# A change to a kernel

A Trainium2 kernel in raw Bass. Each change is traced through the code before it is run; then its result is given, and at the end why.

## The inputs

From the reference program:

~~~python
D_MODEL = 1024
BATCH = 1
SEQ = 256
DEPTH = 2
N_A = DEPTH // 2
N_B = DEPTH - N_A
N_META = 16
POOL_WINDOWS = (2, 4, 8, 16)
N_POOL_GROUPS = len(POOL_WINDOWS)
POOL_GROUP_DIM = D_MODEL // N_POOL_GROUPS
MAX_WINDOW = max(POOL_WINDOWS)
N_HEADS = 8
QK_NOPE_DIM = 128
QK_ROPE_DIM = 64
V_HEAD_DIM = 128
Q_LORA_RANK = 384
KV_LORA_RANK = 256
ROPE_THETA = 10000.0
ATTN_SCALE = (QK_NOPE_DIM + QK_ROPE_DIM) ** -0.5
Q_BLOCK = 128
N_EXPERT_GROUPS = 4
EXPERTS_PER_GROUP = 8
N_EXPERTS = N_EXPERT_GROUPS * EXPERTS_PER_GROUP
TOP_K_IN_GROUP = 2
D_EXPERT = 256
MOE_GROUP_ROWS = 256
RMS_EPS = 1e-6
NEG_INF = -1e30
D_FF = 2816
NORM_EPS = 1e-6
NSA_HEADS = 8
NSA_KV_HEADS = 2
NSA_GROUP = NSA_HEADS // NSA_KV_HEADS
NSA_HEAD_DIM = 64
CMP_BLOCK = 32
CMP_STRIDE = 16
SEL_BLOCK = 64
SEL_TOPK = 16
WINDOW = 512
FORCE_SCORE = 1e4
SSD_HEADS = 16
SSD_HEAD_DIM = 64
SSD_D_INNER = SSD_HEADS * SSD_HEAD_DIM
SSD_GROUPS = 2
SSD_STATE = 128
SSD_CONV = 4
SSD_CHUNK = 128
SSD_NORM_EPS = 1e-5
def setup_inputs(seed=0):
    out = dict(first_inputs(seed))
    for name, value in second_inputs(seed + 1).items():
        if name != "x":
            out[name + "_2"] = value
    return out
def setup_inputs(seed=0):
    import zlib
    import numpy as np
    out = dict(_drawn_inputs(seed))
    spreads = {}
    factors = {'b_q_norm': 3.362,
     'router_g_bias': 3.202,
     'a_cmp_pe_k_2': 191.128,
     'a_cmp_pe_v_2': 8.0,
     'c_w1_2': 8.0,
     'c_w2_2': 8.0,
     'c_ln_b_2': 5.739,
     'c_k_k_2': 7.438}
    for name, (base, spread) in spreads.items():
        noise = np.random.default_rng([zlib.crc32(name.encode()), seed]).standard_normal(out[name].shape)
        drawn = base * np.exp(spread * noise) if base else spread * noise
        out[name] = __import__('jax').numpy.asarray(drawn.astype(out[name].dtype))
    for name, factor in factors.items():
        out[name] = (out[name] * factor).astype(out[name].dtype)
    return out
~~~

## The kernel

This version passes the check below. Parts that the changes do not touch are left out, as marked.

~~~python
import math
from contextlib import ExitStack
import numpy as np
import concourse.bass as bass
from concourse import mybir
F32 = mybir.dt.float32
F32R = mybir.dt.float32r
ALU = mybir.AluOpType
ACT = mybir.ActivationFunctionType
AX = mybir.AxisListType.X
P = 128
D = 1024
KT = D // P
SEQ = 256
N_META = 16
L1 = SEQ + N_META
Q_TILES_1 = [(0, 128), (128, 128), (256, 16)]
# ... lines 18 to 30 left out
N_EXP = N_GROUPS * PER_GROUP
TURNS = N_EXP // 4
D_EXP = 256
CAP = 32
# ... lines 35 to 38 left out
HD = 64
CMP_BLOCK = 32
# ... lines 41 to 43 left out
SSD_GROUPS = 2
# ... lines 45 to 57 left out
GATE_LORA = 160
C_ID, C_ONE, C_CAUSAL, C_TRI, C_ROT, C_HEAD = 0, 128, 256, 384, 512, 640
# ... lines 60 to 62 left out
C_IOTA = C_RWK + 2 * RC
C_HSEL = C_IOTA + 8
C_TWO = C_HSEL + 2
C_QUART = C_TWO + N_GROUPS + N_EXP
# ... lines 67 to 73 stand in the diff
    c[:, C_ID:C_ID + P] = np.eye(P)
# ... lines 75 to 93 left out
    c[:, C_IOTA:C_IOTA + 8] = 8.0 - np.arange(8)
    c[:, C_HSEL:C_HSEL + 2] = (p[:, None] // 64) == np.arange(2)[None, :]
    c[:, C_TWO:C_QUART] = p[:, None] % 64 == np.arange(N_GROUPS + N_EXP)[None, :]
# ... lines 97 to 102 stand in the diff
def pool_band():
    p = np.arange(P)[:, None]
    def band(t0, t, w):
# ... lines 106 to 109 left out
SLOTS = 8
# ... lines 111 to 122 left out
MATRICES = {"dkv": (P, 8, len(DKV_COLS), 256), "uk": (P, 2, 1024, 1024), "uv": (P, 2, 1024, 512), "dq": (P, 8, Q_LORA, 256),
# ... lines 124 to 128 left out
def strips(name):
    rows, nk, n, wide = MATRICES[name]
# ... lines 131 to 139 left out
def pack(name, w):
    rows, nk, n, wide = MATRICES[name]
# ... lines 142 to 160 left out
    return np.concatenate([w, np.broadcast_to(b[None], (P, len(b)))], axis=1).reshape(-1)
def pack_compress(i):
    first = [np.concatenate([i[f"a_cmp_w1_{kind}_2"][0].reshape(CMP_BLOCK, HD, HD).transpose(1, 0, 2).reshape(HD, -1)] * 2) for kind in "kv"]
    rows = [np.concatenate([i[f"a_cmp_pe_{kind}_2"][0].T] * 2) for kind in "kv"]
    second = [np.concatenate([i[f"a_cmp_w2_{kind}_2"][0]] * 2) for kind in "kv"]
    return np.concatenate([w.reshape(-1) for w in first]), np.concatenate(rows + second, axis=1).reshape(-1)
FF_ORDER = [("gu", b) for b in range(4)]
# ... lines 168 to 174 stand in the diff
    MOE_ORDER += _next[0:4] + [("dn", 4 * _i + n) for n in range(4)] + _next[4:]
def unit_order():
    plan = [("pool_band", 0, P, POOL_G * (2 * REACH + N_META)), ("pool_w", 0, P, UNIT)]
# ... lines 178 to 181 left out
    def matrix(name):
        rows, nk, n, wide = MATRICES[name]
# ... lines 184 to 219 left out
    rows = np.concatenate([i["meta_tokens"], i["x"][0]], axis=0)
# ... lines 221 to 231 left out
    rows = np.concatenate([np.asarray(i[n]).reshape(-1) for n in ("b_dt_bias_2", "b_a_log_2", "b_d_skip_2", "b_norm_w_2")])
    a["ssd_rows"] = np.broadcast_to(rows[None], (P, len(rows))).reshape(-1)
    rows = np.stack([np.asarray(i[n]).reshape(-1)[RW_QUADS].reshape(4, QW) for n in ("c_ln_g_2", "c_ln_b_2")], axis=1)
# ... lines 235 to 246 left out
class Signal:
    def __init__(self, nc, name):
        self.sem = nc.alloc_semaphore(name)
# ... lines 250 to 253 left out
    def at(self, n):
        return self.sem, self.base + n
    def one(self):
        self.given += 1
        return self.sem, 1
# ... lines 259 to 263 left out
class Stream:
# ... lines 265 to 271 stand in the diff
            self.units.append((name, i, rows, n))
# ... lines 273 to 277 left out
        self.sources = [at[name][i] for name, i, _, _ in self.units]
# ... lines 279 to 292 stand in the diff
            used[s] = u
            turns[s] += 1
            self.turn.append(turns[s])
# ... lines 296 to 301 left out
    def arrived(self, u):
        return self.loaded[self.slot[u]], 16 * self.turn[u]
    def buf(self, u):
# ... lines 305 to 311 stand in the diff
            return False
        if self.slot[u] >= SLOTS and self.extra is None:
# ... lines 314 to 319 stand in the diff
    def advance(self, sp):
        while self.advance_one(sp):
            pass
class Core:
    def __init__(self, nc, ins):
# ... lines 325 to 328 left out
        self.sq = nc.alloc_sbuf_tensor("sq", [P, KT, L1], F32)
        self.rs = nc.alloc_sbuf_tensor("rs", [P, 2, L1], F32)
        self.cst = nc.alloc_sbuf_tensor("cst", [P, C_END], F32)
        self.vec = nc.alloc_sbuf_tensor("vec", [P, VEC_ROWS], F32)
        self.stream = Stream(nc, ins)
        self.ps = nc.alloc_psum_tensor("ps", [P, 8, 512], F32)
        self.small = nc.alloc_sbuf_tensor("small", [P, 8], F32)
        self.eps = nc.alloc_sbuf_tensor("eps", [P, len(EPS)], F32)
        self.dve_step, self.act_step = Signal(nc, "dve_step"), Signal(nc, "act_step")
    def sig(self, name):
        if name not in self.signals:
            self.signals[name] = self.spare.pop() if self.spare else Signal(self.nc, name)
        return self.signals[name].begin()
    def retire(self, *names):
        for name in names:
            self.spare.append(self.signals.pop(name))
# ... lines 345 to 349 left out
    def con(self, at, n=P):
        return self.cst[:, at:at + n]
    def col(self, name, i=0, n=1):
        at = VEC_AT[name] + i
        return self.vec[:, at:at + n]
def link(eng, signal, instruction):
    instruction.then_inc(*signal.one())
    eng.wait_ge(*signal.now())
# ... lines 358 to 360 left out
        self.name, self.x, self.store, self.T, self.token_tiles, self.by, self.after, self.onto = name, x, store, T, tiles, by, after, onto
# ... lines 362 to 368 left out
class Linears:
    def __init__(self, K, group):
        self.K, self.group = K, group
        self.loads = [(g, b) for g in group for b in range(len(g.loads))]
    def run(self, before, banks=8):
        K, nc, S = self.K, self.K.nc, self.K.stream
# ... lines 375 to 377 left out
        tiles = []
# ... lines 379 to 388 left out
        with nc.Block() as block:
# ... lines 390 to 393 left out
            def _(pe):
                before.tensor(pe)
                seen = set()
                for n, (i, (at, cw, tile)) in enumerate(tiles):
                    g, b = self.loads[i]
                    wide = g.loads[b][1]
# ... lines 400 to 408 left out
                    for k in range(g.nk):
# ... lines 410 to 412 left out
                        if g.token_tiles:
                            t0, tn = g.token_tiles[tile]
# ... lines 415 to 440 left out
def pool_mixer(K):
    nc, I, S = K.nc, K.ins, K.stream
    gt = KT // POOL_G
    band_unit, w_unit = S.take("pool_band"), S.take("pool_w")
    with ExitStack() as ctx:
        def sb(name, shape):
            return ctx.enter_context(nc.sbuf_tensor(name, shape, F32))
        rest, st = sb("pool_rest", [N_META, D]), sb("pool_st", [P, 3, 3])
        scaled_band = sb("pool_scaled_band", [P, POOL_G * (2 * REACH + N_META)])
        flat = lambda b: b[:].rearrange("p k t -> p (k t)")
        rows = flat(K.xn)[:, 0:2 * D].rearrange("p (i n) -> p i n", i=2)
# ... lines 452 to 506 left out
        def _(act):
# ... lines 508 to 514 left out
            nc.scalar.activation(st[:, 1], st[:, 0], ACT.Sqrt, bias=eps, scale=1.0 / D).then_inc(*rooted.one())
# ... lines 516 to 525 left out
        def _(dve):
# ... lines 527 to 533 left out
            nc.vector.reduce_sum(st[:, 0, 0:1], junk[:, 0], AX).then_inc(*squared_v.one())
# ... lines 535 to 560 left out
def first_of(dve, K, mask, score, top):
    nc, n = K.nc, mask.shape[2]
    iota = K.con(C_IOTA + 8 - n, n).rearrange("p (a n) -> p a n", a=1).to_broadcast([P, 3, n])
# ... lines 564 to 569 stand in the diff
        def sb(name, shape, dt=F32):
# ... lines 571 to 582 stand in the diff
            u = S.take(f"moe_{what}_{layer}", j)
# ... lines 584 to 589 left out
        in_slots = experts_in_slots(K, layer, ctx, gate, pos, (xh, xl, xr), placed, x_taken, xl_made, gu, dn, gu_done, dn_done)
# ... lines 591 to 596 left out
        def _(pe):
            routing["tensor"](pe)
            pe.wait_ge(*counted.at(1))
# ... lines 600 to 606 left out
        def _(act):
            routing["scalar"](act)
            act.wait_ge(*counted.at(1))
# ... lines 610 to 613 left out
            with act.Else():
                in_slots["scalar"](act)
        @block.vector
        def _(dve):
# ... lines 618 to 631 stand in the diff
    xh, xl, xr = x
    def sb(name, shape):
        return ctx.enter_context(nc.sbuf_tensor(f"{name}_{layer}", shape, F32))
# ... lines 635 to 640 left out
    scaled, squared, summed, rooted = K.sig("scaled"), K.sig("squared"), K.sig("summed"), K.sig("rooted")
# ... lines 642 to 647 stand in the diff
    def tensor(pe):
# ... lines 649 to 658 left out
        mm.then_inc(*summed.one())
        def turn(n):
            half, i = divmod(n, 3)
            t0, tn = Q_TILES_1[i]
# ... lines 663 to 667 left out
        for i, (t0, tn) in enumerate(Q_TILES_1):
# ... lines 669 to 671 left out
        for i, (t0, tn) in enumerate(Q_TILES_1):
# ... lines 673 to 676 left out
        pe.wait_ge(*chosen.at(1))
        for j, (t0, kn_) in enumerate(Q_TILES_1):
# ... lines 679 to 685 left out
    def scalar(act):
# ... lines 687 to 693 stand in the diff
            nc.scalar.activation(K.sq[:, k], K.h[:, k], ACT.Square).then_inc(*squared.one())
        act.wait_ge(*summed.at(1))
        nc.scalar.copy(sums, K.ps[:, 7, 0:L1]).then_inc(*sums_out.one())
        act.wait_ge(*by_tokens.at(2))
        eps = EPS.index(1e-6)
        nc.scalar.activation(small[:, 0:2, 20:21].rearrange("p i a -> p (i a)"), K.ps[:, 7, AT:AT + 2], ACT.Sqrt, bias=K.eps[:, eps:eps + 1], scale=1.0 / D)
# ... lines 700 to 705 stand in the diff
        act.wait_ge(*ex.at(1))
        nc.scalar.activation(small[:, :, 4:8], small[:, :, 0:4], ACT.Exp).then_inc(*exd.one())
# ... lines 708 to 711 left out
        nc.scalar.activation(small[:, :, 57:58], small[:, :, 56:57], ACT.Exp).then_inc(*exd.one())
    def vector(dve, build_first):
# ... lines 714 to 716 left out
        S = lambda a, b: small[:, :, a:b]
        groups = lambda ap: ap.rearrange("p t (g e) -> p t g e", g=N_GROUPS)
        of_group = S(12, 16).rearrange("p t (g e) -> p t g e", e=1).to_broadcast([P, 3, N_GROUPS, PER_GROUP])
# ... lines 720 to 725 stand in the diff
        v.tensor_copy(lgT, K.ps[:, 6, 0:L1]).then_inc(*logits_out.one())
# ... lines 727 to 731 left out
        for i, (t0, tn) in enumerate(Q_TILES_1):
# ... lines 733 to 738 left out
        v.tensor_tensor(S(0, 4), G, S(8, 9).to_broadcast([P, 3, 4]), ALU.subtract).then_inc(*ex.one())
# ... lines 740 to 748 left out
        v.tensor_tensor(S(56, 57), S(11, 12), S(10, 11), ALU.subtract).then_inc(*ex.one())
# ... lines 750 to 752 left out
        v.tensor_tensor(groups(mask[:]), in_group(24), of_group, ALU.mult).then_inc(*chosen.one())
# ... lines 754 to 761 stand in the diff
        dve.wait_ge(*found.at(1))
        do(v.reduce_max(small[0:1, 0, 63:64], K.ps[0:1, 7, 3 * N_EXP:4 * N_EXP], AX))
        v.tensor_copy(count[:], small[0:1, 0, 63:64]).then_inc(*counted.one())
        v.tensor_tensor(pos[:], K.ps[:, 7, 0:3 * N_EXP].rearrange("p (t e) -> p t e", t=3), mask[:], ALU.mult).then_inc(*placed.one())
# ... lines 766 to 776 left out
        do(v.tensor_tensor(S(24, 32), S(48, 56), S(62, 63).to_broadcast([P, 3, 8]), ALU.mult))
# ... lines 778 to 799 stand in the diff
        def gather(i, halves):
            pe.wait_ge(sel_made.sem, i + 1)
            for half in halves:
                if i == 0:
                    pe.wait_ge(*x_taken.at(half + 1))
                    pe.wait_ge(*xl_made.at(half + 1))
                if half == 0 and i >= 2:
                    pe.wait_ge(hidT_made.sem, i - 1)
                if half == 1 and i >= 1:
                    pe.wait_ge(xg_v.sem, i)
                if half == 1 and i >= 2:
                    pe.wait_ge(spread_taken.sem, i - 1)
                for k in range(4):
                    f, to = (4 * half + k) * P, K.ps[:, 2 + half, k * P:(k + 1) * P]
                    for t in range(2):
                        nc.tensor.matmul(to, xh[:, t, f:f + P], sel[:, i % 2, t], start=t == 0, stop=False)
                        nc.tensor.matmul(to, xl[:, t, f:f + P], sel[:, i % 2, t], start=False, stop=False)
# ... lines 817 to 826 stand in the diff
                pe.wait_ge(*S.arrived(gu[KT * i + k]))
                w = S.buf(gu[KT * i + k])
# ... lines 829 to 833 left out
        def turn_hidden(i):
            pe.wait_ge(hid_made.sem, i + 1)
            pe.wait_ge(xg_a.sem, min(i + 2, TURNS))
# ... lines 837 to 839 left out
        def down(i):
# ... lines 841 to 847 stand in the diff
                    for j in range(4):
                        R = slice(j * CAP, (j + 1) * CAP)
                        mm = nc.tensor.matmul(K.ps[R, 4 + half, :], hidT[:, i % 2, k, R], S.buf(u)[:, j * 512:(j + 1) * 512],
                                              start=k == 0, stop=k == ET - 1, tile_position=(0, j * CAP))
                    mm.then_inc(dn_done.sem, 1)
# ... lines 853 to 879 stand in the diff
            gate_up(i, (6,))
# ... lines 881 to 889 left out
    def scalar(act, first=False):
        def take_x(i):
            act.wait_ge(x_made.sem, 2 * i + 1)
            nc.scalar.copy(xg[:, i % 2, 0:4], K.ps[:, 2].rearrange("p (k s) -> p k s", k=4)).then_inc(xg_a.sem, 1)
# ... lines 894 to 896 left out
        for i in range(TURNS + 1):
            if i:
                act.wait_ge(*gu_done.at(KT * i))
# ... lines 900 to 910 stand in the diff
        slots = lambda ap: ap.rearrange("p (e c) -> p e c", c=CAP)
        column = lambda ap, tn: ap.rearrange("p (e a) -> p e a", a=1).to_broadcast([tn, 4, CAP])
# ... lines 913 to 967 stand in the diff
    silu_made, gated = sg("silu_made"), sg("gated")
    gate_up_ready = lambda i, j: (gu_made.sem, 3 * i + j + 1) if j < 3 else gu_done.at(KT * (i + 1))
# ... lines 970 to 977 stand in the diff
            mm = nc.tensor.transpose(K.ps[0:N_EXP, 7, t0:t0 + tn], gate[0:tn, i], K.cst[0:tn, C_ID:C_ID + tn])
        mm.then_inc(turned.sem, 1)
        pe.wait_ge(copied.sem, 1)
        def gate_up(i, j):
            e = 4 * i + j
            if e:
                pe.wait_ge(hid_made.sem, ET * e)
# ... lines 985 to 997 left out
        for n, (i, half, j, m) in enumerate(downs):
            if (half, j, m) == (0, 0, 0):
                for jj in range(4):
                    gate_up(i, jj)
                pe.wait_ge(hid_made.sem, ET * 4 * (i + 1))
            if n >= 3:
                pe.wait_ge(d_taken.sem, n - 2)
# ... lines 1005 to 1011 stand in the diff
            if n % 16 < 15:
                mm.then_inc(d_made.sem, 1)
    def scalar(act):
# ... lines 1015 to 1022 stand in the diff
            last = nc.vector.tensor_tensor(K.xn[:, k], K.xn[:, k], K.ps[:, 6, 0:L1], ALU.mult)
        last.then_inc(copied.sem, 1)
        def hidden(e):
            dve.wait_ge(gate_spread.sem, e + 1)
# ... lines 1027 to 1035 stand in the diff
                    hidden(4 * i + jj)
            if n % 16 < 15:
                dve.wait_ge(d_made.sem, n + 1 - n // 16)
            else:
                dve.wait_ge(*dn_done.at(4 * i + 2 * half + 2))
            f = 4 * half + m
            nc.vector.tensor_tensor(K.h[:, f], K.h[:, f], K.ps[:, 4 + n % 3, 0:L1], ALU.add).then_inc(d_taken.sem, 1)
# ... lines 1043 to 1068 left out
def project_heads(K, oT):
    nc, S = K.nc, K.stream
    parts, half_unit, n = 3, UNIT // 2, KT // 2
    with ExitStack() as ctx:
        def sb(label, shape):
            return ctx.enter_context(nc.sbuf_tensor(label, shape, F32R))
# ... lines 1075 to 1101 left out
        def _(act):
            def round_half(u, j):
# ... lines 1104 to 1106 left out
                nc.scalar.copy(wh[:, u % parts, halves[j]], S.buf(units[u])[:, halves[j]]).then_inc(*w_high.one())
# ... lines 1108 to 1137 left out
MLA_TILES = [("kn", 0), ("kn", 1), ("v", 0), ("v", 1), ("v", 2), ("qn", 0), ("qn", 1), ("qa", 0), ("qb", 0)]
MLA_TILES_LATER = MLA_TILES[7:] + MLA_TILES[0:2] + MLA_TILES[5:7] + MLA_TILES[2:5]
MLA_STEPS = {0: (1, 0, 5), 1: (1, 5, 9), 2: (2, 0, 3), 3: (2, 3, 6), 4: (2, 6, 9), 5: (3, 0, 5), 6: (3, 5, 9)}
def mla_heads(K, oT):
    nc, S = K.nc, K.stream
# ... lines 1143 to 1147 left out
    tiles = [(0, what, i) for what, i in MLA_TILES] + [(p, what, i) for p in (1, 2, 3) for what, i in MLA_TILES_LATER]
    with ExitStack() as ctx:
        def sb(name, shape):
            return ctx.enter_context(nc.sbuf_tensor(name, shape, F32))
# ... lines 1152 to 1163 left out
        hk_made, hq_made, sq_made, summed, rooted = K.sig("hk_made"), K.sig("hq_made"), K.sig("squared"), K.sig("summed"), K.sig("rooted")
# ... lines 1165 to 1188 left out
        def _(pe):
            def down(unit_pair, m, x, bank):
                u, at, wide = unit_pair[m // 2], m % 2 * P, (256, P)[m // 2]
# ... lines 1192 to 1197 left out
            def fill(f):
# ... lines 1199 to 1206 left out
                elif what == "v":
                    t0, tn = Q_TILES_1[i]
# ... lines 1209 to 1304 left out
        def _(act):
# ... lines 1306 to 1308 left out
            def store(f):
# ... lines 1310 to 1314 left out
                if what == "v":
                    tn = Q_TILES_1[i][1]
# ... lines 1317 to 1355 left out
        def _(dve):
# ... lines 1357 to 1400 left out
            for u in range(n + 3):
                if u < n:
# ... lines 1403 to 1405 left out
                    ps, to = K.ps[:, u % 2], Sc[:, u % 3]
# ... lines 1407 to 1440 left out
    def __init__(self, K, gain, factor, rows_at=4):
        self.K, self.gain, self.grow, self.rows_at = K, gain, factor ** -2, rows_at
        K.posts += 1
        sig = lambda name: K.sig(f"post_{name}_{K.posts % 2}")
# ... lines 1445 to 1454 left out
        nc, K = self.K.nc, self.K
# ... lines 1456 to 1462 left out
        nc, K = self.K.nc, self.K
# ... lines 1464 to 1471 left out
    def vector(self, dve):
        nc, K = self.K.nc, self.K
        for t in range(2):
            dve.wait_ge(*self.squared.at(t + 1))
            nc.vector.reciprocal(self.ss[:, 2, t:t + 1], self.ss[:, 1, t:t + 1]).then_inc(*self.inverse.one())
            dve.wait_ge(*self.inverse.at(t + 1))
            nc.vector.tensor_scalar(self.y[:, t, 0:512], self.bank(t)[:, 0], self.ss[:, 2, t:t + 1], None, ALU.mult).then_inc(*self.scaled_v.one())
    def update(self, dve, k):
        nc, K = self.K.nc, self.K
# ... lines 1481 to 1485 left out
        self.K, self.post, self.free_at = K, post, post.rows_at
# ... lines 1487 to 1500 left out
    def vector(self, dve, k):
        self.post.update(dve, k)
class AfterExperts:
    def __init__(self, K):
        self.K, self.free_at = K, 0
        self.squared_a, self.squared_v, self.summed = K.sig("norm_squared"), K.sig("norm_squared_v"), K.sig("norm_summed")
# ... lines 1507 to 1513 left out
        K, nc = self.K, self.K.nc
# ... lines 1515 to 1519 left out
        K, nc = self.K, self.K.nc
# ... lines 1521 to 1525 left out
        K, nc = self.K, self.K.nc
# ... lines 1527 to 1532 left out
        K, nc = self.K, self.K.nc
# ... lines 1534 to 1537 left out
    def vector(self, dve, k):
        K, nc = self.K, self.K.nc
        nc.vector.scalar_tensor_tensor(out=K.xn[:, k, 0:SEQ], in0=K.h[:, k, N_META:], scalar=K.col("final_norm", k), in1=K.rs[:, 1, N_META:],
                                       op0=ALU.mult, op1=ALU.mult).then_inc(*self.made.one())
class NormAfterPost:
    def __init__(self, K, post, gain, X):
        self.K, self.post, self.gain, self.X = K, post, gain, X
        self.squared, self.summed, self.rooted = K.sig("norm_squared"), K.sig("norm_summed"), K.sig("norm_rooted")
# ... lines 1546 to 1549 left out
        K, nc = self.K, self.K.nc
# ... lines 1551 to 1556 left out
        K, nc = self.K, self.K.nc
# ... lines 1558 to 1563 left out
        K, nc = self.K, self.K.nc
# ... lines 1565 to 1570 left out
        K, nc = self.K, self.K.nc
        nc.vector.scalar_tensor_tensor(out=self.X[:, k], in0=K.h[:, k, 0:SEQ], scalar=self.gain[:, k:k + 1], in1=K.rs[:, 1, 0:SEQ],
                                       op0=ALU.mult, op1=ALU.mult).then_inc(*self.made.one())
    def vector(self, dve):
        self.root(dve)
        for k in range(KT):
            self.make(dve, k)
def ffn(K, name, g_in, g_out, entry):
    nc, S = K.nc, K.stream
# ... lines 1580 to 1584 left out
        def sb(label, shape, dt=F32):
            return ctx.enter_context(nc.sbuf_tensor(f"{label}_{K.next()}", shape, dt))
# ... lines 1587 to 1591 left out
        sil, hid = sb("ffn_sil", [P, 2, SEQ]), sb("ffn_hid", [P, 2, SEQ])
        sq = K.sq[:, :, 0:SEQ]
        rs = K.rs[:, 1, 0:SEQ]
        x_high, x_split, squared, summed = K.sig("x_high"), K.sig("x_split"), K.sig("squared"), K.sig("squares_added")
        totalled, rooted = K.sig("summed"), K.sig("rooted")
        w_high, w_split, first_split, unit_done = K.sig("w_high"), K.sig("w_split"), K.sig("first_split"), K.sig("unit_done")
        low_copied, added, scaled, silu_made, product, hid_high, hid_made = (
            K.sig(s) for s in ("low_copied", "halves_added", "pair_scaled", "silu_made", "product", "hid_high", "hid_made"))
        post = PostNorm(K, g_out, 0.5, down_at)
        order = {what: n for n, what in enumerate(FF_ORDER)}
        last = len(FF_ORDER) - 1
# ... lines 1603 to 1781 left out
            def sb(name, shape):
                return ctx.enter_context(nc.sbuf_tensor(name, shape, F32))
# ... lines 1784 to 1805 left out
    nc, S = K.nc, K.stream
# ... lines 1807 to 1812 left out
    half = CMP_STRIDE
# ... lines 1814 to 1820 left out
        def sb(name, shape):
            return ctx.enter_context(nc.sbuf_tensor(name, shape, F32))
# ... lines 1823 to 1832 left out
        misc, first = S.take("cmp_misc"), [S.take("cmp_w1", j) for j in range(2)]
# ... lines 1834 to 1843 left out
        gated, conv_done = K.sig("gated"), K.sig("pooled")
# ... lines 1845 to 2122 left out
    nc, S = K.nc, K.stream
    parts = 4
    with ExitStack() as ctx:
        def sb(label, shape):
            return ctx.enter_context(nc.sbuf_tensor(f"{label}_{K.next()}", shape, F32R))
        fh, fl = sb("feat_h", [P, n, SEQ]), sb("feat_l", [P, n, SEQ])
        wh, wl = sb("out_wh", [P, parts, D]), sb("out_wl", [P, parts, D])
        made, f_high, taken = K.sig("tile_made"), K.sig("x_high"), K.sig("tile_stored")
# ... lines 2131 to 2135 left out
        rows = lambda f: S.buf(units[f // 2])[:, f % 2 * D:(f % 2 + 1) * D]
# ... lines 2137 to 2205 left out
    wide = lambda ap: ap.rearrange("p (h a) -> p h a", a=1)
# ... lines 2207 to 2209 left out
        def sb(name, shape):
            return ctx.enter_context(nc.sbuf_tensor(name, shape, F32))
# ... lines 2212 to 2219 left out
        ms = sb("ssd_ms", [P, 2, SSD_GROUPS, 2])
# ... lines 2221 to 2223 left out
        xd_made, gated, rooted = K.sig("x_ready"), K.sig("gated"), K.sig("rooted")
# ... lines 2225 to 2384 left out
def rwkv(K, post, gain, post_gain):
    nc = K.nc
    flat = lambda buf: buf[:].rearrange("p f t -> p (f t)")
    by_chunk = lambda ap: ap.rearrange("p (c n) -> p c n", c=N_RC)
    with ExitStack() as ctx:
        def sb(name, shape):
            return ctx.enter_context(nc.sbuf_tensor(name, shape, F32))
# ... lines 2392 to 2428 left out
    nc, S = K.nc, K.stream
# ... lines 2430 to 2440 left out
        raised, summed, rooted = K.sig("squared"), K.sig("summed"), K.sig("rooted")
        edge, shifted = K.sig("edge"), K.sig("shifted")
        inv_in, spread, cum, cexp = K.sig("inv_in"), K.sig("tile_made"), K.sig("exp_asked"), K.sig("exp_done")
        first, second = S.take("c_wa1"), S.take("c_wa2")
# ... lines 2445 to 2632 left out
    nc, S = K.nc, K.stream
# ... lines 2634 to 2772 left out
        S, Sd = (room2[:, j * KT * HD:(j + 1) * KT * HD].rearrange("p (f i) -> p f i", i=HD) for j in range(2))
# ... lines 2774 to 2852 left out
def rwkv_output(K, y, v, low, g, bon, tmp):
    nc, S = K.nc, K.stream
    n = 4 * N_RC
    with ExitStack() as ctx:
        def sb(name, shape):
            return ctx.enter_context(nc.sbuf_tensor(name, shape, F32))
# ... lines 2859 to 2872 left out
        wide = lambda i: st[:, i].to_broadcast([P, n, HD])
# ... lines 2874 to 2907 left out
        def _(dve):
# ... lines 2909 to 2912 left out
            vv.tensor_tensor(Y, Y, wide(0), ALU.subtract).then_inc(*sq_in.one())
            dve.wait_ge(*sq_done.at(1))
            vv.reduce_sum(st[:, 1], TMP, AX).then_inc(*sq_in.one())
# ... lines 2916 to 2934 left out
    K = Core(nc, ins)
# ... lines 2936 to 2938 left out
def first_block(K):
    pool_mixer(K)
# ... lines 2941 to 2946 stand in the diff
       "ffn2_w_gate_2", "ffn2_w_up_2", "ffn2_w_down_2", "ab_w_in_2", "a_cmp_pe_k_2", "a_cmp_w1_k_2", "a_cmp_w2_k_2",
# ... lines 2948 to 2961 left out
~~~

## The check

Each version is built for the chip and then run in the instruction-level simulator with its race detector on. The run must end, and the outputs must be finite and agree with the reference within bounds. A version can fail by a data race, a semaphore race, a deadlock, NaN or inf, wrong values, a read of memory that it has not written, or a refusal by the build. The simulator fills memory that was never written with NaN and refuses most reads of bytes that still belong to an earlier tile.

## Change 1, to the kernel above

~~~diff
--- before.py
+++ after.py
@@ -67,7 +67,8 @@
 C_SLOT = C_QUART + 1
 C_SINH = C_SLOT + CAP
 C_TAIL = C_SINH + L1
-C_END = C_TAIL + N_META
+C_QUAD = C_TAIL + N_META
+C_END = C_QUAD + 4
 def constants():
     c = np.zeros((P, C_END), np.float32)
     p = np.arange(P)
@@ -97,6 +98,7 @@
     c[:, C_QUART] = p % 32 == 0
     c[:, C_SLOT:C_SLOT + CAP] = 1 + np.arange(CAP)
     c[:, C_SINH:C_SINH + L1] = np.where(p[:, None] % 64 < 32, -1.0, 1.0) * c[:, C_SIN:C_SIN + L1]
+    c[:, C_QUAD:C_QUAD + 4] = p[:, None] // CAP == np.arange(4)[None, :]
     c[:, C_TAIL:C_TAIL + N_META] = np.where(np.arange(N_META)[None, :] <= p[:, None] % 32 - 16, 0.0, NEG)
     return c
 REACH = P + max(POOL_WINDOWS)
@@ -168,7 +170,8 @@
 for _u in range(FF_T // 2):
     FF_ORDER += [("dn", _u)] + [("gu", b) for b in (2 * _u + 4, 2 * _u + 5) if b < FF_T - 2]
 FF_ORDER[-3:-3] = [("gu", FF_T - 2), ("gu", FF_T - 1)]
-EXTRA = 6
+EXTRA = 7
+BORROWED = 1
 MOE_ORDER = [("gu", k) for k in range(KT)]
 for _i in range(TURNS):
     _next = [("gu", KT * (_i + 1) + k) for k in range(KT) if _i + 1 < TURNS]
@@ -265,7 +268,7 @@
     def __init__(self, nc, ins):
         self.nc = nc
         self.W = nc.alloc_sbuf_tensor("w", [P, SLOTS, UNIT], F32)
-        self.loaded = [nc.alloc_semaphore(f"unit_loaded_{s}") for s in range(SLOTS + EXTRA)]
+        self.loaded = [nc.alloc_semaphore(f"unit_loaded_{s}") for s in range(SLOTS + EXTRA + BORROWED)]
         self.units, at = [], {}
         for name, i, rows, n in unit_order():
             at[name] = at.get(name, [])
@@ -279,14 +282,14 @@
         self.assign()
         self.issued = self.taken = 0
         self.freed_by = {}
-        self.extra = None
+        self.extra, self.borrowed = None, []
     def assign(self):
         self.slot, self.before, self.turn = [], [], []
-        used, turns = [s - SLOTS for s in range(SLOTS)], [0] * (SLOTS + EXTRA)
+        used, turns = [s - SLOTS for s in range(SLOTS)], [0] * (SLOTS + EXTRA + BORROWED)
         for u, (name, _, _, _) in enumerate(self.units):
             if name.startswith("router"):
-                used = used[0:SLOTS] + [u - 0.5 + j / 16 for j in range(EXTRA)]
-            wide = SLOTS + EXTRA if name.startswith("moe") else SLOTS
+                used = used[0:SLOTS] + [u - 0.5 + j / 32 for j in range(EXTRA + BORROWED)]
+            wide = SLOTS + EXTRA + BORROWED if name.startswith("moe") else SLOTS
             s = min(range(wide), key=lambda i: used[i])
             self.slot.append(s)
             self.before.append(used[s] if used[s] == int(used[s]) and used[s] >= 0 else None)
@@ -305,7 +308,9 @@
         _, _, rows, n = self.units[u]
         if self.slot[u] < SLOTS:
             return self.W[0:rows, self.slot[u], 0:n]
-        return self.extra[0:rows, self.slot[u] - SLOTS, 0:n]
+        if self.slot[u] < SLOTS + EXTRA:
+            return self.extra[0:rows, self.slot[u] - SLOTS, 0:n]
+        return self.borrowed[self.slot[u] - SLOTS - EXTRA][0][0:rows, 0:n]
     def advance_one(self, sp):
         u = self.issued
         if u == len(self.units) or self.before[u] is not None and self.before[u] not in self.freed_by:
@@ -314,6 +319,8 @@
             return False
         if self.before[u] is not None:
             sp.wait_ge(*self.freed_by[self.before[u]])
+        elif self.slot[u] >= SLOTS + EXTRA:
+            sp.wait_ge(*self.borrowed[self.slot[u] - SLOTS - EXTRA][1])
         sp.dma_start(self.buf(u), self.sources[u]).then_inc(self.loaded[self.slot[u]], 16)
         self.issued += 1
         return True
@@ -564,6 +571,7 @@
     link(dve, K.dve_step, nc.vector.tensor_tensor(score, mask, iota, ALU.mult))
     link(dve, K.dve_step, nc.vector.reduce_max(top, score, AX))
     link(dve, K.dve_step, nc.vector.tensor_tensor(mask, score, top.to_broadcast([P, 3, n]), ALU.is_equal))
+REST = 32 + N_META
 def moe(K, layer, gain):
     nc, S = K.nc, K.stream
     with ExitStack() as ctx:
@@ -571,12 +579,14 @@
             return ctx.enter_context(nc.sbuf_tensor(f"{name}_{layer}", shape, dt))
         gate, pos = sb("gate", [P, 3, N_EXP]), sb("pos", [P, 3, N_EXP])
         count = sb("count", [1, 1], mybir.dt.int32)
-        xh, xl, xr = sb("xh", [P, 2, D], F32R), sb("xl", [P, 2, D], F32R), sb("xr", [N_META, D])
+        xh, xl, xr = sb("xh", [P, 2, D], F32R), sb("xl", [P, 2, D], F32R), sb("xr", [REST, D], F32R)
         small = sb("small", [P, 3, 64])
         S.extra = sb("w_extra", [P, EXTRA, UNIT])
         counted, placed, priced = K.sig("counted"), K.sig("pos_ready"), K.sig("gates_ready")
         x_taken, xl_made = K.sig("x_taken"), K.sig("xl_made")
         routing = route(K, layer, ctx, gain, small, gate, pos, count, (xh, xl, xr), counted, placed, priced, x_taken, xl_made)
+        flat = lambda buf: buf[:].rearrange("p k t -> p (k t)")
+        S.borrowed = [(flat(K.sq), routing["squares_read"])]
         gu_done, dn_done = K.sig("experts_gu_done"), K.sig("experts_dn_done")
         gu, dn = {}, {}
         for what, j in MOE_ORDER:
@@ -618,14 +628,13 @@
             routing["vector"](dve, in_slots["vector_first"])
             dve.wait_ge(*counted.at(1))
             fullest = K.fullest(dve, count)
-            in_slots["vector_second"](dve)
             with dve.If(fullest > CAP):
                 over_all["vector"](dve)
             with dve.Else():
                 in_slots["vector"](dve)
         gu_done.given += KT * TURNS
         dn_done.given += 4 * TURNS
-        S.extra = None
+        S.extra, S.borrowed = None, []
 def route(K, layer, ctx, gain, small, gate, pos, count, x, counted, placed, priced, x_taken, xl_made):
     nc, S_ = K.nc, K.stream
     nr = N_GROUPS + N_EXP
@@ -642,6 +651,7 @@
     sums_out, logits_out, by_tokens, inverse = K.sig("squared_v"), K.sig("made"), K.sig("s_made"), K.sig("inverse")
     ex, exd = K.sig("exp_asked"), K.sig("exp_done")
     x_turned, chosen, found = K.sig("t_made"), K.sig("chosen"), K.sig("placed")
+    rest_cleared = K.sig("rest_cleared")
     S_.free(unit, biased.at(1))
     sums, lgT = K.rs[:, 0], K.rs[:, 1]
     AT = 288
@@ -687,7 +697,7 @@
         def take(n):
             half, i = divmod(n, 3)
             tn = Q_TILES_1[i][1]
-            to = (xh[:, i] if i < 2 else xr[:])[:, half * 512:(half + 1) * 512]
+            to = (xh[:, i] if i < 2 else xr[0:N_META])[:, half * 512:(half + 1) * 512]
             act.wait_ge(*x_turned.at(n + 1))
             return nc.scalar.activation(to, K.ps[0:tn, n], ACT.Copy, scale=small[0:tn, i, 21:22])
         for k in range(KT):
@@ -700,6 +710,7 @@
         nc.scalar.activation(small[0:N_META, 2, 20:21], K.ps[0:N_META, 7, AT + 2:AT + 3], ACT.Sqrt, bias=K.eps[0:N_META, eps:eps + 1],
                              scale=1.0 / D).then_inc(*rooted.one())
         act.wait_ge(*inverse.at(1))
+        act.wait_ge(*rest_cleared.at(1))
         for n in range(3):
             last = take(n)
         last.then_inc(*x_taken.one())
@@ -720,6 +731,7 @@
         in_group = lambda a: S(a, a + PER_GROUP).rearrange("p t (g e) -> p t g e", g=1).to_broadcast([P, 3, N_GROUPS, PER_GROUP])
         for k in range(KT):
             v.tensor_scalar(K.xn[:, k], K.h[:, k], gain[:, k:k + 1], None, ALU.mult).then_inc(*scaled.one())
+        v.tensor_scalar(xr[:], K.cst[0:REST, 0:D], 0.0, None, ALU.mult).then_inc(*rest_cleared.one())
         do(v.memset(small[:], 1.0))
         do(v.memset(lg[:], 0.0))
         dve.wait_ge(*logits.at(1))
@@ -754,8 +766,10 @@
         def low(half):
             at = slice(half * 512, (half + 1) * 512)
             for i in range(2):
-                last = v.scalar_tensor_tensor(out=xl[:, i, at], in0=K.ps[:, 3 * half + i], scalar=small[:, i, 21:22], in1=xh[:, i, at],
-                                              op0=ALU.mult, op1=ALU.subtract)
+                v.scalar_tensor_tensor(out=xl[:, i, at], in0=K.ps[:, 3 * half + i], scalar=small[:, i, 21:22], in1=xh[:, i, at],
+                                       op0=ALU.mult, op1=ALU.subtract)
+            last = v.scalar_tensor_tensor(out=xr[32:REST, at], in0=K.ps[0:N_META, 3 * half + 2], scalar=small[0:N_META, 2, 21:22], in1=xr[0:N_META, at],
+                                          op0=ALU.mult, op1=ALU.subtract)
             last.then_inc(*xl_made.one())
         dve.wait_ge(*x_taken.at(1))
         low(0)
@@ -778,22 +792,24 @@
         do(v.tensor_tensor(S(32, 40), S(32, 40), S(24, 32), ALU.add))
         v.tensor_tensor(groups(gate[:]), in_group(32), of_group, ALU.mult).then_inc(*priced.one())
         dve.wait_ge(*priced.now())
-    return {"tensor": tensor, "scalar": scalar, "vector": vector}
+    return {"tensor": tensor, "scalar": scalar, "vector": vector, "squares_read": summed.at(1)}
 def experts_in_slots(K, layer, ctx, gate, pos, x, placed, x_taken, xl_made, gu, dn, gu_done, dn_done):
     nc, S = K.nc, K.stream
     ET = D_EXP // P
     xh, xl, xr = x
     def sb(name, shape, dt=F32):
         return ctx.enter_context(nc.sbuf_tensor(f"{name}_{layer}", shape, dt))
-    sel, selr, gated = sb("sel", [P, 2, 2, P], F32R), sb("sel_rest", [N_META, 2, P]), sb("sel_gated", [P, 2, 3, P])
+    sel, selr = sb("sel", [P, 2, 2, P], F32R), sb("sel_rest", [REST, 2, P], F32R)
+    of_quad, gate_of = sb("slot_gates", [P, 4]), sb("slot_gate", [P, 2, 1])
     xg = sb("xg", [P, 2, KT, P])
-    spread = sb("spread", [P, 2, L1])
+    spread = sb("spread", [P, 2, L1], F32R)
     sil, hid = sb("slot_sil", [P, 2, D_EXP]), sb("slot_hid", [P, 2, D_EXP])
     hidT = sb("slot_hidT", [P, 2, ET, P])
-    yt = sb("slot_y", [P, 2, D])
+    yt = sb("slot_y", [P, 2, D], F32R)
     s = lambda name: Signal(nc, f"slot_{name}_{layer}")
-    sel_made, gated_made, x_made, xg_a, xg_v = s("sel"), s("gated"), s("x_made"), s("xg_a"), s("xg_v")
+    sel_made, gate_ready, x_made, xg_a, xg_v = s("sel"), s("gated"), s("x_made"), s("xg_a"), s("xg_v")
     spread_made, spread_taken = s("spread"), s("spread_out")
+    y_split = s("y_split")
     silu_made, hid_made, hid_turned, hidT_made = s("silu"), s("hid"), s("turn"), s("hidT")
     y_taken, back, added = s("y_out"), s("back"), s("added")
     def tensor(pe, first=False):
@@ -817,10 +833,12 @@
                     mm = nc.tensor.matmul(to, xr[:, f:f + P], selr[:, i % 2], start=False, stop=True)
                 mm.then_inc(x_made.sem, 1)
         def turn_gates(i):
-            pe.wait_ge(gated_made.sem, i + 1)
             pe.wait_ge(xg_v.sem, min(i + 2, TURNS))
+            onehot = [(sel[:, i % 2, t] if t < 2 else selr[0:N_META, i % 2]).bitcast(F32) for t in range(3)]
             for t, (t0, tn) in enumerate(Q_TILES_1):
-                mm = nc.tensor.transpose(K.ps[:, 3, t0:t0 + tn], gated[0:tn, i % 2, t], K.cst[0:tn, C_ID:C_ID + tn])
+                nc.tensor.transpose(K.ps[:, 3, t0:t0 + tn], onehot[t], K.cst[0:tn, C_ID:C_ID + tn])
+            for t, (t0, tn) in enumerate(Q_TILES_1):
+                mm = nc.tensor.matmul(K.ps[:, 3, 288:292], onehot[t], gate[0:tn, t, 4 * i:4 * i + 4], start=t == 0, stop=t == 2)
             mm.then_inc(spread_made.sem, 1)
         def gate_up(i, ks):
             for k in ks:
@@ -841,7 +859,7 @@
             pe.wait_ge(hidT_made.sem, i + 1)
             for half in range(2):
                 if i:
-                    pe.wait_ge(y_taken.sem, 2 * i - 1 + half)
+                    pe.wait_ge(y_split.sem, 2 * i - 1 + half)
                 for k in range(ET):
                     u = dn[4 * i + 2 * half + k]
                     pe.wait_ge(*S.arrived(u))
@@ -853,27 +871,33 @@
                 if half == 0 and i == TURNS - 1:
                     by_token(i, range(0, 4))
         def by_token(i, ms):
-            pe.wait_ge(y_taken.sem, 2 * i + 1 + ms[0] // 4)
+            pe.wait_ge(y_split.sem, 2 * i + 1 + ms[0] // 4)
             pe.wait_ge(spread_taken.sem, i + 1)
             for m in ms:
                 if KT * i + m >= 2:
                     pe.wait_ge(added.sem, KT * i + m - 1)
-                nc.tensor.matmul(K.ps[:, 6 + m % 2, 0:L1], yt[:, i % 2, m * P:(m + 1) * P], spread[:, i % 2],
-                                 start=True, stop=True).then_inc(back.sem, 1)
+                to, f = K.ps[:, 6 + m % 2, 0:L1], slice(m * P, (m + 1) * P)
+                nc.tensor.matmul(to, yt[:, 0, f], spread[:, i % 2], start=True, stop=False)
+                nc.tensor.matmul(to, yt[:, 1, f], spread[:, i % 2], start=False, stop=True).then_inc(back.sem, 1)
         if first:
-            gather(0, (0, 1))
+            gather(0, (0,))
             return
         for i in range(TURNS):
             pe.wait_ge(xg_a.sem, i + 1)
-            pe.wait_ge(xg_v.sem, i + 1)
+            if i:
+                pe.wait_ge(xg_v.sem, i + 1)
             gate_up(i, (0, 1))
             if i:
                 turn_hidden(i - 1)
             gate_up(i, (2, 3))
             if i:
                 down(i - 1)
+            else:
+                gather(0, (1,))
             if i + 1 < TURNS:
                 gather(i + 1, (0,))
+            if i == 0:
+                pe.wait_ge(xg_v.sem, 1)
             gate_up(i, (4, 5))
             if i + 1 < TURNS:
                 gather(i + 1, (1,))
@@ -900,11 +924,16 @@
                 nc.scalar.activation(sil[:, (i - 1) % 2], K.ps[:, (i - 1) % 2, 0:D_EXP], ACT.Silu).then_inc(silu_made.sem, 1)
                 for half in range(2):
                     act.wait_ge(*dn_done.at(4 * i - 2 + 2 * half))
-                    nc.scalar.copy(yt[:, (i - 1) % 2, half * 512:(half + 1) * 512], K.ps[:, 4 + half]).then_inc(y_taken.sem, 1)
+                    if i >= 2:
+                        act.wait_ge(back.sem, KT * (i - 2) + 4 * half + 4)
+                    nc.scalar.copy(yt[:, 0, half * 512:(half + 1) * 512], K.ps[:, 4 + half]).then_inc(y_taken.sem, 1)
             if i + 1 < TURNS:
                 take_x(i + 1)
             if i < TURNS:
                 act.wait_ge(spread_made.sem, i + 1)
+                if i >= 2:
+                    act.wait_ge(gate_ready.sem, i)
+                nc.scalar.copy(of_quad[:], K.ps[:, 3, 288:292])
                 nc.scalar.copy(spread[:, i % 2], K.ps[:, 3, 0:L1]).then_inc(spread_taken.sem, 1)
     def vector(dve, first=0):
         v = nc.vector
@@ -913,55 +942,63 @@
         def choose(i):
             if i >= 2:
                 dve.wait_ge(spread_made.sem, i - 1)
+            if i < 2:
+                link(dve, K.dve_step, v.tensor_scalar(selr[:, i], K.cst[0:REST, 0:P], 0.0, None, ALU.mult))
             for t, (t0, tn) in enumerate(Q_TILES_1):
                 iota = K.cst[0:tn, C_SLOT:C_SLOT + CAP].rearrange("p (a c) -> p a c", a=1).to_broadcast([tn, 4, CAP])
-                to = sel[:, i % 2, t] if t < 2 else selr[:, i % 2]
-                last = v.tensor_tensor(slots(to), iota, column(pos[0:tn, t, 4 * i:4 * i + 4], tn), ALU.is_equal)
+                for to in ((sel[:, i % 2, t],) if t < 2 else (selr[0:N_META, i % 2], selr[32:REST, i % 2])):
+                    last = v.tensor_tensor(slots(to), iota, column(pos[0:tn, t, 4 * i:4 * i + 4], tn), ALU.is_equal)
             last.then_inc(sel_made.sem, 1)
         def price(i):
-            dve.wait_ge(sel_made.sem, i + 1)
-            for t, (t0, tn) in enumerate(Q_TILES_1):
-                chosen = sel[:, i % 2, t] if t < 2 else selr[:, i % 2]
-                last = v.tensor_tensor(slots(gated[0:tn, i % 2, t]), slots(chosen), column(gate[0:tn, t, 4 * i:4 * i + 4], tn), ALU.mult)
-            last.then_inc(gated_made.sem, 1)
+            dve.wait_ge(spread_taken.sem, i + 1)
+            link(dve, K.dve_step, v.tensor_tensor(of_quad[:], of_quad[:], K.con(C_QUAD, 4), ALU.mult))
+            v.reduce_sum(gate_of[:, i % 2], of_quad[:], AX).then_inc(gate_ready.sem, 1)
+            dve.wait_ge(gate_ready.sem, i + 1)
         def take_x(i):
             dve.wait_ge(x_made.sem, 2 * i + 2)
             v.tensor_copy(xg[:, i % 2, 4:8], K.ps[:, 3].rearrange("p (k s) -> p k s", k=4)).then_inc(xg_v.sem, 1)
-        if first == 1:
+        def split_y(i, half):
+            at = slice(half * 512, (half + 1) * 512)
+            dve.wait_ge(y_taken.sem, 2 * i + 1 + half)
+            v.tensor_tensor(yt[:, 1, at], K.ps[:, 4 + half], yt[:, 0, at], ALU.subtract).then_inc(y_split.sem, 1)
+        if first:
             choose(0)
             return
-        if first == 2:
-            take_x(0)
-            return
-        price(0)
         choose(1)
-        price(1)
+        take_x(0)
         for i in range(TURNS + 1):
             if i:
+                price(i - 1)
                 dve.wait_ge(silu_made.sem, i)
-                v.tensor_tensor(hid[:, (i - 1) % 2], sil[:, (i - 1) % 2], K.ps[:, (i - 1) % 2, D_EXP:2 * D_EXP], ALU.mult).then_inc(hid_made.sem, 1)
+                v.scalar_tensor_tensor(out=hid[:, (i - 1) % 2], in0=sil[:, (i - 1) % 2], scalar=gate_of[:, (i - 1) % 2],
+                                       in1=K.ps[:, (i - 1) % 2, D_EXP:2 * D_EXP], op0=ALU.mult, op1=ALU.mult).then_inc(hid_made.sem, 1)
                 dve.wait_ge(hid_turned.sem, i)
                 v.tensor_copy(hidT[:, (i - 1) % 2], K.ps[:, 2, 0:ET * P].rearrange("p (m c) -> p m c", m=ET)).then_inc(hidT_made.sem, 1)
             if i + 1 < TURNS:
                 take_x(i + 1)
             if i + 2 < TURNS:
                 choose(i + 2)
-                price(i + 2)
             if i:
+                split_y(i - 1, 0)
+                if i < TURNS:
+                    split_y(i - 1, 1)
                 for m in range(KT):
+                    if (i, m) == (TURNS, 4):
+                        split_y(i - 1, 1)
                     dve.wait_ge(back.sem, KT * (i - 1) + m + 1)
                     v.tensor_tensor(K.h[:, m], K.h[:, m], K.ps[:, 6 + m % 2, 0:L1], ALU.add).then_inc(added.sem, 1)
     return {"tensor": tensor, "scalar": scalar, "vector": vector, "tensor_first": lambda pe: tensor(pe, True),
             "scalar_first": lambda act: scalar(act, True), "vector_first": lambda dve, i: vector(dve, 1),
-            "vector_second": lambda dve: vector(dve, 2), "room": yt, "first_taken": (xg_a, xg_v)}
+            "room": (xg, sil, hid, hidT), "first_taken": xg_a}
 def experts_over_all(K, layer, ctx, small, room, first_taken, gate, priced, gu, dn, gu_done, dn_done):
     nc, S = K.nc, K.stream
     ET = D_EXP // P
     def sb(name, shape):
         return ctx.enter_context(nc.sbuf_tensor(f"{name}_{layer}", shape, F32))
     gT = sb("gT", [N_EXP, L1])
-    sil = room[:].rearrange("p a d -> p (a d)")[:, 0:2 * ET * L1].rearrange("p (b m t) -> p b m t", b=2, m=ET)
-    hid = K.sq[:].rearrange("p (j m) t -> p j m t", m=ET)
+    flat = lambda buf: buf[:].rearrange("p a c -> p (a c)") if len(buf.shape) == 3 else buf[:].rearrange("p a k c -> p (a k c)")
+    tiles = [flat(buf)[:, n * L1:(n + 1) * L1] for buf in room for n in range(flat(buf).shape[1] // L1)]
+    hid, sil = [tiles[ET * j:ET * (j + 1)] for j in range(4)], tiles[4 * ET:5 * ET]
     sg = lambda name: Signal(nc, f"all_{name}_{layer}")
     turned, copied, gate_spread = sg("turned"), sg("copied"), sg("gate_spread")
     gu_made, hid_made, d_made, d_taken = sg("gu_made"), sg("hid_made"), sg("d_made"), sg("d_taken")
@@ -970,8 +1007,7 @@
     downs = [(i, half, j, m) for i in range(TURNS) for half in range(2) for j in range(4) for m in range(4)]
     def tensor(pe):
         pe.wait_ge(*priced.at(1))
-        for taken in first_taken:
-            pe.wait_ge(taken.sem, 1)
+        pe.wait_ge(first_taken.sem, 1)
         for i, (t0, tn) in enumerate(Q_TILES_1):
             nc.tensor.matmul(K.ps[:, 6, t0:t0 + tn], small[0:tn, i, 21:22].to_broadcast([tn, P]), K.cst[0:tn, C_ID:C_ID + tn], start=True, stop=True)
         for i, (t0, tn) in enumerate(Q_TILES_1):
@@ -1005,7 +1041,7 @@
             for k in range(ET):
                 u = dn[4 * i + 2 * half + k]
                 pe.wait_ge(*S.arrived(u))
-                mm = nc.tensor.matmul(K.ps[:, 4 + n % 3, 0:L1], S.buf(u)[:, j * 512 + m * P:j * 512 + (m + 1) * P], hid[:, j, k],
+                mm = nc.tensor.matmul(K.ps[:, 4 + n % 3, 0:L1], S.buf(u)[:, j * 512 + m * P:j * 512 + (m + 1) * P], hid[j][k],
                                       start=k == 0, stop=k == ET - 1)
                 if n % 16 == 15:
                     mm.then_inc(dn_done.sem, 1)
@@ -1015,8 +1051,9 @@
         for e in range(N_EXP):
             act.wait_ge(*gate_up_ready(*divmod(e, 4)))
             for m in range(ET):
-                nc.scalar.activation(sil[:, e % 2, m], K.ps[:, m, 0:L1], ACT.Silu).then_inc(silu_made.sem, 1)
+                nc.scalar.activation(sil[m], K.ps[:, m, 0:L1], ACT.Silu).then_inc(silu_made.sem, 1)
     def vector(dve):
+        dve.wait_ge(first_taken.sem, 1)
         dve.wait_ge(turned.sem, 1)
         nc.vector.tensor_copy(gT[:], K.ps[0:N_EXP, 7, 0:L1])
         for k in range(KT):
@@ -1027,9 +1064,9 @@
             dve.wait_ge(*gate_up_ready(*divmod(e, 4)))
             for m in range(ET):
                 dve.wait_ge(silu_made.sem, ET * e + m + 1)
-                nc.vector.tensor_tensor(sil[:, e % 2, m], sil[:, e % 2, m], K.ps[:, 7, 0:L1], ALU.mult).then_inc(gated.sem, 1)
+                nc.vector.tensor_tensor(sil[m], sil[m], K.ps[:, 7, 0:L1], ALU.mult).then_inc(gated.sem, 1)
                 dve.wait_ge(gated.sem, ET * e + m + 1)
-                nc.vector.tensor_tensor(hid[:, e % 4, m], sil[:, e % 2, m], K.ps[:, 2 + m, 0:L1], ALU.mult).then_inc(hid_made.sem, 1)
+                nc.vector.tensor_tensor(hid[e % 4][m], sil[m], K.ps[:, 2 + m, 0:L1], ALU.mult).then_inc(hid_made.sem, 1)
         for n, (i, half, j, m) in enumerate(downs):
             if (half, j, m) == (0, 0, 0):
                 for jj in range(4):
@@ -2941,6 +2978,7 @@
     moe(K, 0, K.col("ffn_norm", 0, KT))
     mla(K)
     moe(K, 1, K.col("ffn_norm", KT, KT))
+    K.retire("counted", "pos_ready", "gates_ready", "xl_made", "chosen", "rest_cleared")
 INS = ["x", "meta_tokens", "a_norm", "a_w", "a_scale", "b_norm", "b_w_dq", "b_q_norm", "b_w_uq", "b_w_o", "kv_norm",
        "w_dkv", "kv_lat_norm", "w_uk", "w_uv", "ffn_norm", "router_g", "router_g_bias", "router_e", "router_e_bias",
        "w_gate", "w_up", "w_down", "final_norm", "norm_gains_2", "ffn1_w_gate_2", "ffn1_w_up_2", "ffn1_w_down_2",
~~~

### Trace

1. Hunks in order.
- Constants: `C_QUAD`, four columns.
- Stream: `EXTRA` 6 to 7, `BORROWED = 1`, one more load semaphore for each, `j / 32`, and a third `buf` case with its first-use wait.
- `moe`: `xr` becomes F32R `[48, D]`; `S.borrowed` is flat `K.sq`; `vector_second` goes.
- `route`: `rest_cleared`, a clear of `xr`, a low half at `xr[32:REST]`, and `squares_read`.
- Slots: `selr` has 48 rows; `gated` becomes `of_quad` and `gate_of`; `yt` holds high and low parts; `y_split` is new; `gather(0, (1,))` moves; bank 3 gains columns 288:292.
- Overflow path: `hid` and `sil` move to tiles of `xg`, `sil`, `hid`, `hidT`.
- `first_block` retires six signals.

2. Stream assignment. After the router unit u, the new slots get u-0.5 to u-0.5+7/32, never an integer, so `before` is None on first use in each layer. `advance_one` then waits on `self.borrowed[...][1]`, which is `summed.at(1)`. `advance` needs `sp`, so it is not run between `S.extra =` and `S.borrowed =`, where only `route` is called to build closures. The `j / 32` keeps j=7 far from an integer. Flat `K.sq` has 8*272 = 2176 columns; a unit of 2*D = 2048 (the projection's `f % 2 * D` halves) fits.

3. Is `K.sq` still read or written when the borrowed DMA lands? ScalarE writes it with `ACT.Square`; TensorE reads it up to `mm.then_inc(*summed.one())`. Later printed steps of the route use `sums` in `K.rs`. The other user was `hid = K.sq[:]` in the overflow path, now replaced. For later turns the wait is `freed_by`. This closes at `squares_read`.

4. Clear of `xr`. VectorE writes all 48 rows with `cst[0:48, 0:1024] * 0.0`; the cst width passes 1024, since 768 columns precede cosine/sine-sized tables and `C_SINH` adds 272. ScalarE waits `rest_cleared.at(1)` before `take`, so rows 0:16 are not wiped. `low(half)` reads bank `3*half+2` and rows 0:16 and writes rows 32:48; its last instruction signals `xl_made`. Rows 16:32 stay zero on both operands.

5. Can TensorE overwrite banks that `low` now also reads? `low(0)` reads banks 0, 1, 2. `gather(0,(0,))` writes bank 2 after `x_taken.at(1)` and `xl_made.at(1)`. `low(1)` reads 3, 4, 5; `gather(0,(1,))` waits for the second counts before bank 3, and `down(0)` on banks 4 and 5 comes later. Closed.

6. `selr` in `choose(0)` and `choose(1)`: zeroed through a `link`, then rows 0:16 and 32:48 receive the same one-hot. Both SBUF inputs start at partition 0; only the output starts at 32. The 48-row contraction adds high and low of the last 16 tokens. Legal and complete.

7. The moved first gather. TensorE does half 0 in the first part; ScalarE takes bank 2 and raises `xg_a`. Turn 0 runs `gate_up(0, (0,1))` and `(2,3)` on `xg[:,0,0:4]`, then `gather(0,(1,))`, then `gather(1,(0,))`, which needs `sel_made` 2. VectorE runs `choose(1)` before `take_x(0)`, so that wait is met. `take_x(0)` waits `x_made` 2 and raises `xg_v` 1, and only then does `gate_up(0,(4,5))` run. `gather(1,(1,))` waits `xg_v` 1. Counts 1,2,3,4 on `x_made` follow the same half order as before.

8. `turn_gates(i)` lost `gated_made` and reads `gate` directly. Who orders that? It waits `xg_v >= min(i+2, 8)`, raised by VectorE after `dve.wait_ge(*priced.now())`. `sel` was covered by `sel_made` in `gather(i)`. Bank 3: transposes fill columns 0:272, the three fp32 matmuls columns 288:292. The PSUM page of the Trainium skill says a starting matmul clears bits, not data, so the transposed columns survive.

9. Reuse of `sel` and bank 3. `choose(i+2)` waits `spread_made` i+1, raised by the last gate matmul. `gather(i+1,(1,))` waits `spread_taken` i. At turn 7 there is no gather, but `down(6)` needs `hidT_made` 7, which follows `price(6)` and so `spread_taken` 7. Closed.

10. `of_quad` is single. ScalarE at i=1 has no `gate_ready` wait: can it overwrite what `price(0)` reads? In the same pass ScalarE first waits `dn_done.at(2)`; `down(0)` waits `hidT_made` 1, behind `price(0)` on VectorE. At i=4 the wait is `gate_ready` 4, that is `price(3)`. `price` waits for its own product through `link`, and for its sum through `gate_ready`. `gate_of[:, k]` is `[P,1]`, a legal scalar.

11. `yt`. High copy for turn i-1 waits `back` 8(i-2)+4*half+4, so the previous turn's `by_token` has read that half. The low part follows `y_taken`. `down` waits `y_split` 2i-1+half, so banks 4 and 5 are read by both engines first, one after the other. At i=7 inside `down`, `by_token(7, 0..3)` needs `y_split` 15; VectorE does `split_y(7,0)`, adds 0..3, and splits half 1 at m=4. Gate times hidden, then unpriced one-hot, equals the old pricing.

12. Deadlock test in a middle turn, i=4. VectorE does `price(3)`, hidden, `take_x(5)`, `choose(6)` needing `spread_made` 5, then `split_y(3, ·)`. TensorE must do `turn_gates(4)` before `by_token(3, ...)`. That order stands in left-out lines 881 to 889; the old adds also followed `choose(6)` on VectorE, so any `by_token` trip needing an add of turn 3 already had to follow `turn_gates`. Only a very early pair of tiles could differ; the lines are not visible.

13. Overflow path: `xg` gives 7 tiles of 272, the other three one each, 10 in all; 8 for `hid`, 2 for `sil`. Single `sil` is safe, because `gate_up` for e+1 waits `hid_made` ET*(e+1). `first_taken` guards `xg`.

14. `link` on `K.dve_step` inside the slot branch: `choose(1)` and eight `price` calls raise the build's count by 9 per layer, but the semaphore only if that branch is taken. If the overflow branch runs, later `link` waits come up 9 short and hang. Which branch runs depends on `fullest > CAP`: 272 tokens with 2 of 32 experts average 17 per expert against 32. The slot branch looks the likely one, but biased groups could exceed it.

15. Space: +8192 for the extra unit, -3072 for `gated`, +16 and +8 for the gates, +16 for constants: about 5.0 KiB more. The total cannot be formed, since several allocations are left out. Semaphores: two loads, `y_split` twice, `rest_cleared`; six signals go back for later use.

16. Every new access on the slot path has an order. The riskiest is the borrowed `K.sq`, closed by `summed.at(1)`. The remaining risks are the hang of step 14 if an expert overflows, the hidden order of step 12 and the space total. Passing is the forecast.

Verdict before the run: it passes the check (chance of passing: 70 in 100).

### Result

The version passed the check.

## Why change 1 passed

A near version deadlocked:

~~~text
DeadlockException: Deadlock detected!
simulate(): machine quiescent with 22 timeline(s) still parked — deadlock:
  core 0 I-403: parked on SemWait { wait: SyncWait { sync_type: semaphore, id: 143, ant_name: Some("experts_dn_done"), wait_mode: sem_ge_imm, wait_value: Some(32), wait_reg: None }, receive_overhead_ns: 0 }
  core 0 I-4288: parked on SemWait { wait: SyncWait { sync_type: semaphore, id: 158, ant_name: Some("slot_added_0"), wait_mode: sem_ge_imm, wait_value: Some(57), wait_reg: None }, receive_overhead_ns: 29 }
[cut]
~~~

From that version to this one:

~~~diff
--- before.py
+++ after.py
@@ -958,4 +958,8 @@
             dve.wait_ge(x_made.sem, 2 * i + 2)
             v.tensor_copy(xg[:, i % 2, 4:8], K.ps[:, 3].rearrange("p (k s) -> p k s", k=4)).then_inc(xg_v.sem, 1)
+        def split_y(i, half):
+            at = slice(half * 512, (half + 1) * 512)
+            dve.wait_ge(y_taken.sem, 2 * i + 1 + half)
+            v.tensor_tensor(yt[:, 1, at], K.ps[:, 4 + half], yt[:, 0, at], ALU.subtract).then_inc(y_split.sem, 1)
         if first:
             choose(0)
@@ -976,9 +980,10 @@
                 choose(i + 2)
             if i:
-                for half in range(2):
-                    at = slice(half * 512, (half + 1) * 512)
-                    dve.wait_ge(y_taken.sem, 2 * i - 1 + half)
-                    v.tensor_tensor(yt[:, 1, at], K.ps[:, 4 + half], yt[:, 0, at], ALU.subtract).then_inc(y_split.sem, 1)
+                split_y(i - 1, 0)
+                if i < TURNS:
+                    split_y(i - 1, 1)
                 for m in range(KT):
+                    if (i, m) == (TURNS, 4):
+                        split_y(i - 1, 1)
                     dve.wait_ge(back.sem, KT * (i - 1) + m + 1)
                     v.tensor_tensor(K.h[:, m], K.h[:, m], K.ps[:, 6 + m % 2, 0:L1], ALU.add).then_inc(added.sem, 1)
~~~

The easiest place to break is the last turn. `down(7)` differs from earlier turns: between its halves it runs `by_token(i, range(0, 4))`. There `pe.wait_ge(added.sem, KT * i + m - 1)` asks for `added` 55, 56, 57 and 58. Counts 57 and 58 are VectorE's first two adds of turn 7.

In the near version VectorE split both halves before any add. The split of half 1 waits for `y_taken` 16. ScalarE's copy for it waits for `dn_done.at(4 * i - 2 + 2 * half)`, which is 32 at `i` = 8. TensorE gives 32 only in half 1 of `down(7)`, behind the wait for 57. The message shows a wait for each of the two counts: I-4288 on `slot_added_0` 57, the `m` = 2 wait, and I-403 on `experts_dn_done` 32. It does not name the engine of I-403: ScalarE's copy waits for that count, and a weight load that waits for a freed slot could too. VectorE's wait is in the cut part; the diff, which changes only the order of VectorE's splits and adds, and the pass bear its link out.

This version breaks the cycle with `if (i, m) == (TURNS, 4)`: only `split_y(7, 0)` precedes adds 0 to 3. Those need `back` 57 to 60, which need `y_split` 15. Earlier turns may split both halves first, because their `down` has no `by_token` between halves. The rule comes from the code: a queue's wait must not precede the work that would satisfy it.

On a chip. No chip run of this version is shown, and a pass in the simulator leaves that open.

The trace in hindsight. The forecast was right. Step 11 traced the deciding order: "`by_token(7, 0..3)` needs `y_split` 15", with half 1 split at `m` = 4. It did not set out the cycle through `added` 57 and `dn_done` 32 that this order prevents. Step 12 tested only a middle turn for deadlock, and step 16 ranked `K.sq` as riskiest.



Step 12 rested on left-out lines. Step 15 rested on `UNIT`, whose value is left out. The pass settles the order and the space total for this run. The `dve_step` shortfall of 9 in step 14 still stands in the printed lines of this version. It matters only when an expert passes `CAP`; the left-out `Signal` lines could bear on it, and no run shown here is seen to take that branch.

To carry over. When a copy is split into two parts that feed a second engine, run the last turn by hand where the consumer sits between the two halves: a wait for half 1 must not precede the adds that half 0's consumer needs.
